# A change to a kernel

A Trainium2 kernel in Tile. Each change is traced through the code before it is run; then its result is given, and at the end why.

## The inputs

From the reference program:

~~~python
D_MODEL = 1024
BATCH = 1
SEQ = 512
DEPTH = 1
CTX_LEN = 256
GRID_W = 64
S5_WIDTH = 512
S5_GROUP = 16
S5_GROUPS = S5_WIDTH // S5_GROUP
S5_STATE = 64
S5_STEP_MIN = 1e-3
S5_STEP_MAX = 1e-1
N_DIR = 2
CONV_WIDTH = 512
CONV_K = 31
N_BRANCHES = 2
OFF_CONV = S5_WIDTH
OFF_GATE = S5_WIDTH + 2 * CONV_WIDTH
IN_COLS = OFF_GATE + N_BRANCHES * D_MODEL
N_GROUPS = 4
EXPERTS_PER_GROUP = 8
N_EXPERTS = N_GROUPS * EXPERTS_PER_GROUP
TOP_K = 2
D_EXPERT = D_MODEL // 4
N_MOD = 6
NORM_EPS = 1e-6
kernel_name = 'hybrid_s5_conformer_hmoe_dit'
~~~

The reference program's inputs, by name, type and shape:

~~~text
x: float32 [1, 512, 1024]
c: float32 [1, 1024]
ctx: float32 [1, 256, 1024]
c_ctx: float32 [1024]
w_ada: float32 [1, 1024, 6144]
b_ada: float32 [1, 6144]
g_mix: float32 [1, 1024]
g_ffn: float32 [1, 1024]
w_in: float32 [1, 1024, 3584]
s5_lam_re: float32 [1, 2, 32, 64]
s5_lam_im: float32 [1, 2, 32, 64]
s5_log_step: float32 [1, 2, 32]
s5_b_re: float32 [1, 2, 32, 64, 16]
s5_b_im: float32 [1, 2, 32, 64, 16]
s5_c_re: float32 [1, 2, 32, 16, 64]
s5_c_im: float32 [1, 2, 32, 16, 64]
s5_d: float32 [1, 512]
w_glu: float32 [1, 512, 1024]
w_a_out: float32 [1, 512, 1024]
conv_w: float32 [1, 31, 512]
conv_b: float32 [1, 512]
conv_ln_g: float32 [1, 512]
conv_ln_b: float32 [1, 512]
w_b_out: float32 [1, 512, 1024]
w_o: float32 [1, 1024, 1024]
w_route_group: float32 [1, 1024, 4]
b_route_group: float32 [1, 4]
w_route_expert: float32 [1, 1024, 32]
b_route_expert: float32 [1, 32]
w_exp_gate: float32 [1, 32, 1024, 256]
w_exp_up: float32 [1, 32, 1024, 256]
w_exp_down: float32 [1, 32, 256, 1024]
g_final: float32 [1024]
~~~

## The kernel

This version passes the check below. Parts that the changes do not touch are left out, as marked.

~~~python
import math
from contextlib import ExitStack
import concourse.bass as bass
import concourse.tile as tile
from concourse import mybir
from concourse._compat import with_exitstack
from concourse.masks import make_identity
F32 = mybir.dt.float32
F32R = mybir.dt.float32r
BF16 = mybir.dt.bfloat16
I32 = mybir.dt.int32
AF = mybir.ActivationFunctionType
# ... lines 13 to 29 left out
):
    nc = tc.nc
    V, S, G, T, SY = nc.vector, nc.scalar, nc.gpsimd, nc.tensor, nc.sync
    D = 1024
    L, LC = 512, 256
    NL = L + LC
    KD = D // 128
# ... lines 37 to 39 left out
    GB = 4
# ... lines 41 to 47 left out
    const = ctx.enter_context(tc.tile_pool(name="const", bufs=1))
    dram = ctx.enter_context(tc.tile_pool(name="dram", bufs=1, space=DRAM))
# ... lines 50 to 61 left out
    def ps_mm(name, p=128):
        return ps.tile([p, 512], F32, tag="mm", name=name, bufs=4)
    def ps_s5(name, p=128):
        return ps.tile([p, 512], F32, tag="s5", name=name, bufs=2)
    def ps_tp(name, p=128):
        return ps.tile([p, 512], F32, tag="tp", name=name, bufs=2)
# ... lines 68 to 76 left out
        V.tensor_tensor(o, a, b, op=op)
    def gtt(o, a, b, op):
        G.tensor_tensor(o, a, b, op=op)
    def gcopy(o, a):
        G.tensor_scalar(o, a, 1.0, 0.0, op0=ALU.mult, op1=ALU.add)
    ident = const.tile([128, 128], F32, name="ident")
# ... lines 83 to 93 left out
    SY.dma_start(out=cr[0:8], in_=c[0].rearrange("(k p) -> k p", p=128))
    SY.dma_start(out=cr[8:16], in_=c_ctx.rearrange("(k p) -> k p", p=128))
# ... lines 96 to 99 left out
    S5C = s5stack.enter_context(tc.tile_pool(name="s5c", bufs=1, side="right"))
    s5m = s5stack.enter_context(tc.tile_pool(name="s5m", bufs=1, side="right"))
# ... lines 102 to 105 left out
        S.dma_start(out=stp[64 * d:64 * d + 64, :], in_=s5_log_step[0, d:d + 1, :].to_broadcast([64, 32]))
    for i, src in enumerate((s5_lam_re, s5_lam_im)):
        S.dma_start(out=lam_n[:, i, :].rearrange("g (d p) -> g d p", d=2), in_=src[0].rearrange("d g p -> g d p"))
# ... lines 109 to 127 left out
        SY.dma_start(out=xt[:, 2 * h:2 * h + 2], in_=x[0, 256 * h:256 * h + 256].rearrange("(i p) d -> p i d", p=128))
# ... lines 129 to 131 left out
        SY.dma_start(out=raw, in_=w_in[0][:, 256 * i:256 * i + 256].rearrange("(k p) n -> p k n", p=128))
# ... lines 133 to 139 left out
        SY.dma_start(out=ctok[i], in_=ctx_in[0, 128 * i:128 * i + 128])
# ... lines 141 to 144 left out
        SY.dma_start(out=braw, in_=bs[0].rearrange("d g p c -> (d g) (p c)"))
# ... lines 146 to 155 left out
        SY.dma_start(out=dcol[32 * g:32 * g + CH], in_=s5_d[0].rearrange("(b g c) -> g c b", c=CH, g=GB)[g])
# ... lines 157 to 179 left out
        V.tensor_reduce(out=sel32.unsqueeze(2), in_=ident.rearrange("p (c s) -> p s c", c=4), axis=mybir.AxisListType.X, op=ALU.add)
# ... lines 181 to 234 left out
    turn = S5C.tile([128, 32, 24], F32, name="turn")
# ... lines 236 to 239 left out
    def cmul(tt, o_r, o_i, a_r, a_i, b_r, b_i, ta, tb, add=None):
        add = add or tt
# ... lines 242 to 255 left out
        S.activation(rho8, h1, AF.Exp, scale=8.0)
        V.tensor_tensor(th, lam[:, 1, :], stp, op=ALU.mult)
        V.tensor_scalar(kk, th, 1.0 / TWO_PI, MAGIC, op0=ALU.mult, op1=ALU.add)
        V.tensor_scalar(kk, kk, MAGIC, None, op0=ALU.subtract)
# ... lines 260 to 263 left out
        S.activation(h1, th, AF.Sin, scale=0.5)
        V.tensor_scalar(fr, th, 8.0 / TWO_PI, None, op0=ALU.mult)
        V.tensor_scalar(kk, fr, MAGIC, MAGIC, op0=ALU.add, op1=ALU.subtract)
        V.tensor_tensor(fr, fr, kk, op=ALU.subtract)
        V.tensor_copy(frh, fr)
        V.tensor_tensor(frl, fr, frh.bitcast(F32), op=ALU.subtract)
        V.tensor_tensor(h1, h1, h1, op=ALU.mult)
# ... lines 271 to 307 left out
        V.tensor_tensor(den, den, t1, op=ALU.add)
# ... lines 309 to 330 left out
        T.matmul(acc, lhsT=wh, rhs=ah, start=start, stop=False)
        T.matmul(acc, lhsT=wh, rhs=al, start=False, stop=False)
        T.matmul(acc, lhsT=wl, rhs=ah, start=False, stop=stop)
    def split(hi, lo, raw):
        S.activation(hi, raw, AF.Copy)
        V.tensor_tensor(lo, raw, hi.bitcast(F32), op=ALU.subtract)
# ... lines 337 to 342 left out
        SY.dma_start(out=raw, in_=w[:, c0:c0 + n].rearrange("(k p) n -> p k n", p=128))
# ... lines 344 to 361 left out
    with tc.manual_schedule(engines={mybir.EngineType.PE, mybir.EngineType.Activation, mybir.EngineType.DVE, mybir.EngineType.Pool}):
# ... lines 363 to 405 left out
        V.tensor_scalar(tb2, sin, MAGIC, MAGIC, op0=ALU.add, op1=ALU.subtract)
        V.tensor_tensor(sin, sin, tb2, op=ALU.subtract)
# ... lines 408 to 428 left out
        S.activation(cos, sin, AF.Sin, scale=math.pi)
        S.activation(sin, sin, AF.Sin, scale=2 * PI_IN)
        S.activation(cos, cos, AF.Square)
        c1, c2, cb = -2.0, 1.0, ones[:, 0:1]
        V.tensor_scalar(cos, cos, c1, c2, op0=ALU.mult, op1=ALU.add)
# ... lines 434 to 459 left out
        SY.dma_start(out=kd[b], in_=ks[:, 0:15])
# ... lines 461 to 472 left out
        S.activation(hf, pl_, AF.Identity, scale=gsc[:, k, 0:1], bias=mod[:, k, 0:1])
# ... lines 474 to 486 left out
    def uc_part(k, j):
        wh, wl = (a[:, k, :] for a in wu[j])
        pcx = puc[j // 2][:, j % 2, :]
        T.matmul(pcx, lhsT=wh, rhs=ch_[:, k, :], start=(k == 0 and j % 2 == 0), stop=False, skip_group_check=True)
        T.matmul(pcx, lhsT=wh, rhs=cl_[:, k, :], start=False, stop=False, skip_group_check=True)
        T.matmul(pcx, lhsT=wl, rhs=ch_[:, k, :], start=False, stop=(k == KD - 1), skip_group_check=True)
    ybuf = dram.tile([2 * L, D], F32, name="ybuf")
    zero = s5m.tile([64, TC, 128], F32, tag="ys", name="zero", bufs=1).rearrange("p t n -> p (t n)")
    G.memset(zero, 0.0)
    def y_zero(j):
        S.dma_start(out=ybuf.rearrange("(p a) d -> p a d", p=64)[:, 4 * j:4 * j + 4], in_=zero.unsqueeze(1).to_broadcast([64, 4, D]))
    MANM = {mybir.EngineType.PE, mybir.EngineType.Activation}
    with tc.manual_schedule(engines=MANM):
        KO = dict(PRE, cs=lambda: rms_sum(range(4, 6)), cr=lambda: rms_root(slice(4, 6)), cm=lambda: rms_scale(range(4, 6), True),
                  w1=lambda: split_wu(1), bc=s5_bc, bbar=s5_bbar)
        for k in range(KD):
# ... lines 503 to 509 left out
        for b in range(2):
            for nm, f in (("pa", s5_pa), ("vb", s5_vb), ("bd", s5_bd), ("pt", s5_pt), ("pv", s5_pv), ("pk", s5_pk)):
                KO[f"{nm}{b}"] = lambda b=b, f=f: f(b)
        def mml(j):
            mm(j, 2, ps_tp)
            if j in (4, 12):
                load_ada(j + 2, 2, [wraw("wa2")])
        for j in (4, 6, 12, 14):
            KO[f"mm{j}"] = lambda j=j: mml(j)
            KO[f"md{j}"] = lambda j=j: ada_mod(j, 2, mrs[j], ps_tp)
# ... lines 520 to 531 left out
        assert all(o[0:2] in ("pv", "pk", "pt", "vb", "pa", "bd") for o in set(KO) - done), set(KO) - done
    ud = dram.tile([4, 128, TC, NCH], F32, name="ud")
    for j in range(4):
        ub = (t4k("ub") if j < 2 else wp.tile([128, 1024], F32, tag="wx", name="ub2", bufs=2)).rearrange("p (t n) -> p t n", t=TC)
        S.activation(ub[:, ::-1, 32:96], pu[j].rearrange("p (c t) -> p t c", t=TC), AF.Copy)
# ... lines 537 to 539 left out
        SY.dma_start(out=ud[j], in_=ub)
    ysb = []
    uts = {}
    def s5_ut(b):
        if b < NB:
            uts[b] = s5m.tile([128, GB, NCH], F32, tag="ut", name="ut", bufs=2)
            SY.dma_start(out=uts[b], in_=ud[b // 2, 64 * (b % 2):64 * (b % 2) + 64].rearrange("(g q) t n -> (q t) g n", q=CH))
    def s5_in(b):
# ... lines 548 to 550 left out
        for i in range(2):
            for g in range(GB):
                for d in range(2):
                    T.matmul(pv[i][64 * d:64 * d + 64, g, :], lhsT=r["vt"][i][:, g, 64 * d:64 * d + 64], rhs=ut[:, g, ::1 - 2 * d], start=True, stop=True, skip_group_check=True)
# ... lines 555 to 564 left out
        S.copy(rh, rho8[:, GB * b:GB * b + GB].unsqueeze(2).to_broadcast([128, GB, NCH]))
# ... lines 566 to 569 left out
        st = [s5m.tile([128, GB, 64], F32, tag="sst", name=f"st{i}", bufs=4) for i in range(2)]
# ... lines 571 to 573 left out
        V.tensor_tensor(b1, sv[0], co, op=ALU.mult)
        V.tensor_tensor(b2, sv[1], si, op=ALU.mult)
        V.tensor_tensor(b3_, sv[0], si, op=ALU.mult)
        V.tensor_tensor(b4, sv[1], co, op=ALU.mult)
        for d in range(2):
            h = slice(64 * d, 64 * d + 64)
            ett('V')(st[0][h, :, ::1 - 2 * d], b1[h], b2[h], ALU.subtract)
            ett('G')(st[1][h, :, ::1 - 2 * d], b3_[h], b4[h], ALU.add)
        return ut, st
    def s5_read(b, ut, st):
        r = par_r.pop(b)
        pyt = ps_mm("py").rearrange("p (g n) -> p g n", g=GB)
        py = [pyt[64 * (g % 2):64 * (g % 2) + 64, g // 2, :] for g in range(GB)]
        for g2 in range(0, GB, 2):
            for i in range(2):
                for g in (g2, g2 + 1):
                    T.matmul(py[g], lhsT=st[i][:, g, :], rhs=r["cl"][i][:, g, 0:8, :].rearrange("p q h -> p (q h)"),
                             start=(i == 0), stop=False, skip_group_check=True)
            for g in (g2, g2 + 1):
                T.matmul(py[g], lhsT=ut[:, g, 32:96], rhs=r["m"][:, g, :], start=False, stop=True, skip_group_check=True)
# ... lines 594 to 600 left out
    def s5_out(j):
        pt = ps_tp("pt")
        for t in range(TC):
            T.transpose(pt[:, 64 * t:64 * t + 64], ysb[j][:, t, :], ident[0:64, 0:64])
        y = t2k("yt")
        S.activation(y.rearrange("p (c t) -> p c t", t=TC), pt.rearrange("p (t c) -> p c t", t=TC), AF.Copy)
        S.activation(yh[:, j, :], y, AF.Copy)
# ... lines 608 to 626 left out
    def z_split(t):
        if t < len(zt):
# ... lines 629 to 631 left out
            S.activation(zu[t][0], raw, AF.Copy)
            (G if t in ZPOOL else V).tensor_tensor(zu[t][1], raw, zu[t][0].bitcast(F32), op=ALU.subtract)
    def z_tile(t):
# ... lines 635 to 638 left out
        acc = ps_mm("zp")
        for k in range(KD):
            mm3(acc, w[0][:, k, :], w[1][:, k, :], hh[:, k, :], hl[:, k, :], k == 0, k == KD - 1)
# ... lines 642 to 645 left out
        sg = t2k("sg")
        S.activation(sg, acc, AF.Sigmoid)
        if kind == "b":
            jb = t // 4
            V.scalar_tensor_tensor(vp[jb][:, i, :, HALF:HALF + RW], sg.rearrange("p (r t) -> p r t", r=ROWS), 0.0,
                                   zp.pop().rearrange("p (r t) -> p r t", r=ROWS), op0=ALU.add, op1=ALU.mult)
        else:
            SY.dma_start(out=gd[2 * kind + i], in_=sg)
# ... lines 654 to 659 left out
    def conv_diag(j):
        for k0 in (0, 16):
            n = min(16, TAPS - k0)
            V.tensor_tensor(cdg[k0 // 16][:, 0:n], sel32.unsqueeze(1).to_broadcast([128, n, 32]), cwt[:, j, k0:k0 + n].unsqueeze(2).to_broadcast([128, n, 32]), op=ALU.mult)
    def conv_taps(j):
        src = vp[j // 2][:, j % 2]
        d = cdg
        banks = [ps_mm("cp0"), ps_mm("cp1"), ps_tp("cp2"), ps_tp("cp3")]
        for k in range(TAPS):
            c = 32 * (k % 4)
            for r in range(4):
                rs_ = slice(32 * r, 32 * r + 32)
                T.matmul(banks[r][c:c + 32], lhsT=d[k // 16][rs_, k % 16, :], rhs=src[rs_, :, k:k + RW], start=(k < 4), stop=(k >= TAPS - 4), skip_group_check=True)
# ... lines 673 to 675 left out
        for r in range(4):
            t = t2k("cpt")
            S.activation(t, banks[r], AF.Copy)
            cpart[j].append(t)
    def conv_sum(j):
        pc = ps_tp("pcv")
        for r, t in enumerate(cpart.pop(j)):
            T.matmul(pc[32 * r:32 * r + 32], lhsT=sel32, rhs=t, start=True, stop=True, skip_group_check=True)
# ... lines 684 to 687 left out
    adr = dram.tile([8, 512], F32, name="adr")
    araw, aacc, abg = {}, {}, {}
    def ada_load(m):
        if m < 32:
            n, q = divmod(m, 4)
            araw[m] = wp.tile([128, 2, 512], F32, tag="wx", name="wa3", bufs=2)
            SY.dma_start(out=araw[m], in_=w_ada[0][256 * q:256 * q + 256, 2048 + 512 * n:2560 + 512 * n].rearrange("(k p) n -> p k n", p=128))
    def ada_step(m):
# ... lines 696 to 700 left out
        if n in ADA_PE:
            pm = ps_tp("pma")
# ... lines 703 to 712 left out
        for i in range(2):
            k = 2 * q + i
            S.activation(raw[:, i], raw[:, i], AF.Copy, scale=condz[:, k, 8:9])
# ... lines 716 to 718 left out
    def ada_sum(n):
# ... lines 720 to 724 left out
        SY.dma_start(out=bg, in_=rows2(b_ada[0, 2048 + 512 * n:2560 + 512 * n]))
        pr = ps_tp("padr")
        T.matmul(pr[0:np_, 0:w], lhsT=lh, rhs=a[:, 0:w], start=True, stop=True)
        V.tensor_tensor(bg, pr[0:np_, 0:w], bg, op=ALU.add)
        if n in (4, 5):
            gf = t2k("adg", p=np_)[:, 0:w]
            SY.dma_start(out=gf, in_=rows2(g_ffn[0, 512 * (n - 4):512 * (n - 4) + 512]))
            V.scalar_tensor_tensor(bg, bg, 1.0, gf, op0=ALU.add, op1=ALU.mult)
        SY.dma_start(out=rows2(adr[n]), in_=bg)
    def gate_load(ct):
        t = t2k("gl")
        SY.dma_start(out=t, in_=gd[ct])
        return t
    at = [0]
    def ada(n):
        for _ in range(n):
            if at[0] % 4 == 2 and 2 < at[0] <= 32 + 2:
                ada_sum((at[0] - 2) // 4 - 1)
            if at[0] < 32:
                ada_step(at[0])
            at[0] += 1
# ... lines 746 to 753 left out
    with tc.manual_schedule(engines=MANM):
# ... lines 755 to 763 left out
        MID = {"R": lambda b: s5_read(b, *inp.pop(b)), "U": lambda b: s5_ut(b + 2), "P": lambda b: if_(s5_pa, b + 2), "a": lambda b: ada(1),
               "A": lambda b: zt_(3 * b + 3), "B": lambda b: zt_(3 * b + 4), "C": lambda b: zt_(3 * b + 5),
               "O": lambda b: s5_out(b // 2) if b % 2 else None, "D": lambda b: if_(s5_bd, b + 2), "b": lambda b: if_(s5_pv, b + 2),
               "k": lambda b: if_(s5_pk, b + 2), "V": lambda b: if_(s5_vb, b + 3), "T": lambda b: if_(s5_pt, b + 2), "I": lambda b: in_(b + 2)}
        M0 = {"s0": lambda: z_split(0), "s1": lambda: z_split(1), "z0": lambda: z_tile(0), "z1": lambda: z_tile(1), "z2": lambda: z_tile(2),
# ... lines 769 to 771 left out
        for o in (
                "s0 z0 pt1 s1 bd1 z1 i0 pv1 i1 vb2 pk1 z2"
# ... lines 774 to 784 left out
    NE, NGR = 32, 4
# ... lines 786 to 789 left out
    wr_t = mz.tile([128, KD, NLG], F32, name="wr_t")
    G.memset(wr_t, 0.0)
    SY.dma_start(out=wr_t[:, :, 0:4], in_=w_route_group[0].rearrange("(k p) n -> p k n", p=128))
    SY.dma_start(out=wr_t[:, :, 8:NLG], in_=w_route_expert[0].rearrange("(k p) n -> p k n", p=128))
    br_t = mz.tile([128, NLG], F32, name="br_t")
    G.memset(br_t, -3.0e38)
    SY.dma_start(out=br_t[:, 0:4], in_=b_route_group[0:1, :].to_broadcast([128, 4]))
    SY.dma_start(out=br_t[:, 8:NLG], in_=b_route_expert[0:1, :].to_broadcast([128, 32]))
# ... lines 798 to 801 left out
    G.affine_select(out=tri, in_=tri, pattern=[[1, 128]], compare_op=ALU.is_gt, fill=0.0, base=0, channel_multiplier=-1)
# ... lines 803 to 808 left out
    gcopy(pos, posf)
    h2d = dram.tile([L, D], F32, name="h2d")
    x1d = dram.tile([L, D], F32, name="x1d")
# ... lines 812 to 822 left out
    gl_ = [e3.tile([128, 4, L], F32R, tag="er", name=f"gl{i}") for i in range(2)]
# ... lines 824 to 827 left out
    def eraw(name):
# ... lines 829 to 832 left out
        if j < 3:
            return e1.tile([128, 2048], F32, tag="er", name=name)
        if j < 7:
            return e3.tile([128, 2048], F32, tag="er", name=name)
# ... lines 837 to 844 left out
        return mo_[0].tile([128, 2048], F32, tag="er", name=name, bufs=3)
    mo_ = []
    def part_load(src, q=SY):
# ... lines 848 to 858 left out
    EPG = NE // NGR
    DIR = tuple(range(EPG - 1, NE, EPG))
    ND = len(DIR)
    ORD = [x_ for x_ in range(NE) if x_ not in DIR] + list(DIR)
    eraws = {}
    def load_p(m, *a):
        if m < 3 * 32:
            e = m // 3
            eraws.setdefault(e, []).append(part_load((w_exp_gate, w_exp_up, w_exp_down)[m % 3][0, ORD[e]], *a))
# ... lines 868 to 871 left out
    pmu = ps_tp("pmu")
    for j in range(4):
        T.matmul(pmu, lhsT=ones, rhs=cacc[j // 2][:, j % 2], start=(j == 0), stop=(j == 3))
    mu = t2k("mu")
    S.activation(mu, pmu, AF.Copy, scale=1.0 / 512.0)
    pvr = ps_tp("pvr")
    for j in range(4):
        cj = cacc[j // 2][:, j % 2]
        V.tensor_tensor(cj, cj, mu, op=ALU.subtract)
        sq = t2k("sq")
        S.activation(sq, cj, AF.Square)
        T.matmul(pvr, lhsT=ones, rhs=sq, start=(j == 0), stop=(j == 3))
    rs = t2k("rs")
    S.activation(rs, pvr, AF.Sqrt, bias=eps, scale=1.0 / 512.0)
# ... lines 886 to 888 left out
        V.tensor_tensor(cj, cj, rs, op=ALU.mult)
        S.activation(cj, cj, AF.Silu, scale=col("ln_g", j), bias=col("ln_b", j))
    mh = post.tile([128, 8, L], F32R, tag="mh", name="mh")
    ml = post.tile([128, 8, L], F32R, tag="ml", name="ml")
    for jb in range(2):
        raw = wraw("wglu").rearrange("p (a k n) -> p a k n", a=2, k=4)
        for a in range(2):
            SY.dma_start(out=raw[:, a], in_=w_glu[0][:, 512 * a + 256 * jb:512 * a + 256 * jb + 256].rearrange("(k p) n -> p k n", p=128))
        u = [wunit(raw[:, a], f"glu{a}") for a in range(2)]
        for i in range(2):
            ada(1)
            pq = []
            for a in range(2):
                p_ = ps_mm("pglu")
                for k in range(4):
                    mm3(p_, u[a][0][:, k, 128 * i:128 * i + 128], u[a][1][:, k, 128 * i:128 * i + 128], yh[:, k, :], yl[:, k, :], k == 0, k == 3)
                pq.append(p_)
            sg = t2k("sgl")
            one, hf_ = 1.0, 0.5
            S.activation(sg, pq[1], AF.Tanh, scale=0.5)
            V.scalar_tensor_tensor(sg, sg, one, pq[0], op0=ALU.add, op1=ALU.mult)
            S.activation(gl_[0][:, 2 * jb + i, :], sg, AF.Copy, scale=hf_)
            V.scalar_tensor_tensor(gl_[1][:, 2 * jb + i, :], sg, hf_, gl_[0].bitcast(F32)[:, 2 * jb + i, :], op0=ALU.mult, op1=ALU.subtract)
    cy = xp.tile([128, 2, 4, L], F32R, tag="x16", name="cy")
    for j in range(4):
        cj = cacc[j // 2][:, j % 2]
        S.activation(cy[:, 0, j, :], cj, AF.Copy)
        V.tensor_tensor(cy[:, 1, j, :], cj, cy.bitcast(F32)[:, 0, j, :], op=ALU.subtract)
    acc = [modp.tile([128, 2048], F32, tag=t, name=f"acc_{t}") for t in ("ch", "cl")]
    def mod_load(h, r):
        SY.dma_start(out=acc[h][:, 1024 * r:1024 * r + 1024], in_=adr[4 * h + 2 * r:4 * h + 2 * r + 2].rearrange("(o n) d -> o (n d)", o=1).to_broadcast([128, 1024]))
# ... lines 920 to 922 left out
    for jb in range(2):
# ... lines 924 to 928 left out
        for i in range(4):
# ... lines 930 to 932 left out
            for u, ah, al in ((ua, gl_[0], gl_[1]), (ub_, cy[:, 0], cy[:, 1])):
                p_ = ps_mm("pab")
                w_h, w_l = u[i // 2]
                c0 = 128 * (i % 2)
                for k in range(4):
                    mm3(p_, w_h[:, k, c0:c0 + 128], w_l[:, k, c0:c0 + 128], ah[:, k, :], al[:, k, :], k == 0, k == 3)
                pq.append(p_)
# ... lines 940 to 944 left out
            S.activation(mh[:, ct, :], m1, AF.Copy, scale=hf_)
            V.scalar_tensor_tensor(ml[:, ct, :], m1, hf_, mh.bitcast(F32)[:, ct, :], op0=ALU.mult, op1=ALU.subtract)
    ada(35 - at[0])
    for h, r in ((0, 1), (1, 0)):
        mod_load(h, r)
    def logits(plog, src, hf):
        ph = ps_tp("ph")
        for k in range(4):
            T.transpose(ph[:, 128 * k:128 * k + 128], src[:, 128 * k:128 * k + 128], ident)
        ht = t2k("ht")
        S.activation(ht, ph, AF.Copy)
# ... lines 956 to 970 left out
    def route(i):
        rsi = rs2[:, i:i + 1]
        V.tensor_tensor(rsi, ss2[:, i, 0:1], ss2[:, i, 1:2], op=ALU.add)
        S.activation(rsi, rsi, AF.Sqrt, bias=eps, scale=1.0 / D)
        V.reciprocal(rsi, rsi)
        h2 = xgt[i]
        V.scalar_tensor_tensor(h2, h2, rsi, sh2, op0=ALU.mult, op1=ALU.add)
# ... lines 978 to 982 left out
        V.max(out=mxs[:, i, 0], in_=lg[:, 0:8])
        V.max_index(out=mi[:, 0:8], in_max=mxs[:, i, 0], in_values=lg[:, 0:8])
# ... lines 985 to 987 left out
        m3 = lambda t: t.rearrange("p (g e) -> p g e", g=NGR)
        V.tensor_tensor(m3(mlg), m3(lg[:, 8:NLG]), neg.unsqueeze(2).to_broadcast([128, NGR, 8]), op=ALU.add)
        V.max(out=mxs[:, i, 1], in_=mlg)
        V.max_index(out=mi[:, 8:16], in_max=mxs[:, i, 1], in_values=mlg)
        V.tensor_copy(ex[:, i, :], mi[:, 8:10])
        a2 = ab[:, i, 0:2, :]
        V.tensor_tensor(a2, io128[:, 0:NE].unsqueeze(1).to_broadcast([128, 2, NE]), ex[:, i, :].unsqueeze(2).to_broadcast([128, 2, NE]), op=ALU.is_equal)
        V.tensor_tensor(ab[:, i, 2, :], ab[:, i, 0, :], ab[:, i, 1, :], op=ALU.add)
        prk = ps_tp("prk")
        for j in range(i + 1):
            T.matmul(prk[:, 0:NE], lhsT=(onesb if j < i else tri), rhs=ab[:, j, 2, :], start=(j == 0), stop=(j == i))
        for a in range(2):
            V.tensor_tensor(rv[:, i, :, a, :], a2, pos[:, i, :, a].unsqueeze(2).to_broadcast([128, 2, NE]), op=ALU.mult)
        rt = sc_[:, 40:104].rearrange("p (q e) -> p q e", q=2)
        V.tensor_tensor(rt, a2, prk[:, 0:NE].unsqueeze(1).to_broadcast([128, 2, NE]), op=ALU.mult)
        V.tensor_reduce(out=rk[:, i, :].unsqueeze(2), in_=rt, axis=mybir.AxisListType.X, op=ALU.add)
        V.tensor_tensor(oh[:, i], io128.unsqueeze(1).to_broadcast([128, 2, 128]), rk[:, i, :].unsqueeze(2).to_broadcast([128, 2, 128]), op=ALU.is_equal)
    xr = xp.tile([128, 4, D], F32, tag="x16", name="xr")
    SY.dma_start(out=xr, in_=x[0].rearrange("(i p) d -> p i d", p=128))
    for hf in range(2):
# ... lines 1008 to 1011 left out
        for q in range(2):
            raw = wraw("wo").rearrange("p (k n) -> p k n", k=4)
            SY.dma_start(out=raw, in_=w_o[0][512 * q:512 * q + 512, 512 * hf:512 * hf + 512].rearrange("(k p) n -> p k n", p=128))
            for r_ in range(2):
                uo.append(wunit(raw[:, 2 * r_:2 * r_ + 2, :], f"wo{r_}", 2 * q + r_))
        def wo_mm(po, i, k):
# ... lines 1018 to 1021 left out
            T.matmul(po, lhsT=mh[:, k, ts_], rhs=w_l[:, k % 2, :], start=False, stop=(k == KD - 1))
# ... lines 1023 to 1028 left out
        if hf == 0:
            pos_ = [ps_mm("po") for i in range(4)]
            for k in range(KD):
# ... lines 1032 to 1036 left out
        else:
            for i in range(4):
                route_half(i, 0)
                po = ps_mm("po")
                for k in range(KD):
                    wo_mm(po, i, k)
                wo_out(po, i)
                G.dma_start(out=x1d[128 * i:128 * i + 128], in_=xr[:, i, :])
                route_half(i, 1)
                if i > 0:
                    route(i - 1)
            route(3)
    poststack.close()
    smstack.close()
    mo = ctx.enter_context(tc.tile_pool(name="mo", bufs=2, side="right", reuse_waits="tile"))
    mz2 = ctx.enter_context(tc.tile_pool(name="mz2", bufs=1, side="right", reuse_waits="tile"))
# ... lines 1053 to 1068 stand in the diff
    G.iota(tok, pattern=[[128, NT]], base=0, channel_multiplier=1, allow_small_or_imprecise_dtypes=True)
    def weights():
        d = mz2.tile([128, NT, 8], F32, name="wd")
        V.tensor_tensor(d[:, :, 0:4], lgs[:, :, 0:4], mxs[:, :, 0, 0:1].to_broadcast([128, NT, 4]), op=ALU.subtract)
        V.tensor_tensor(d[:, :, 4:5], mxs[:, :, 1, 1:2], mxs[:, :, 1, 0:1], op=ALU.subtract)
        S.activation(d[:, :, 0:5], d[:, :, 0:5], AF.Exp)
        V.tensor_reduce(out=d[:, :, 5:6], in_=d[:, :, 0:4], axis=mybir.AxisListType.X, op=ALU.add)
        V.scalar_tensor_tensor(d[:, :, 6:7], d[:, :, 4:5], 1.0, d[:, :, 5:6], op0=ALU.add, op1=ALU.mult)
        V.reciprocal(pw[:, :, 0:1], d[:, :, 6:7])
        V.tensor_tensor(pw[:, :, 1:2], pw[:, :, 0:1], d[:, :, 4:5], op=ALU.mult)
    BIG = 100000.0
    def indices(pt, p, n, name):
        em = mz2.tile([128, 2, n], F32, tag="ixe", name=name + "_e", bufs=1)[0:p]
        t = mz2.tile([128, 2, n], F32, tag="ixs", name=name + "_s", bufs=1)[0:p]
        V.tensor_copy(t, pt)
# ... lines 1084 to 1086 left out
        ix = mz2.tile([p, 2, n], I32, tag="ix" + name, name=name)
        V.tensor_copy(ix[:, 1], em[:, 1])
        V.tensor_scalar(em[:, 0], em[:, 1], float(L), -float(L), op0=ALU.is_ge, op1=ALU.mult)
        V.tensor_tensor(ix[:, 0], em[:, 0], em[:, 1], op=ALU.add)
        if name == "tb":
            pq = ps_tp("pixh")
            for a in range(2):
                for c in range(2):
                    T.matmul(pq[64 * c:64 * c + 64, n * a:n * a + n], lhsT=ident[:, 64 * a:64 * a + 64], rhs=em[:, 1], start=True, stop=True, skip_group_check=True)
            V.tensor_scalar(ixh.rearrange("p a e -> p (a e)"), pq[:, 0:2 * n], 2.0, cofs, op0=ALU.mult, op1=ALU.add)
        return ix
    ixh = mz2.tile([128, 2, NE], I32, name="ixh")
    pt = ps_tp("ptab")
    n = 0
    for i in range(NT):
        for q in range(2):
# ... lines 1103 to 1108 stand in the diff
    cnt = mz2.tile([1, 5, NE], F32, name="cnt")
    V.tensor_copy(cnt[:, 0], pcnt[0:1, 0:NE])
    SIZES = (16, 32, 48, 64, 96, 128)
    size = mz2.tile([1, NE], I32, name="size")
    V.tensor_scalar(cnt[:, 1], cnt[:, 0], float(SIZES[0]), None, op0=ALU.is_gt)
    for n_ in SIZES[1:-1]:
        V.scalar_tensor_tensor(cnt[:, 1] if n_ < SIZES[-2] else size, cnt[:, 0], float(n_), cnt[:, 1], op0=ALU.is_gt, op1=ALU.add)
    V.tensor_scalar(cnt[:, 2], cnt[:, 0], 128.0, None, op0=ALU.is_gt)
# ... lines 1117 to 1122 stand in the diff
    def gather(xg, idx):
        G.indirect_dma_start(out=xg, out_offset=None, in_=h2d, in_offset=bass.IndirectOffsetOnAxis(ap=idx, axis=0),
                             bounds_check=L - 1, oob_is_err=False)
# ... lines 1126 to 1158 stand in the diff
            for c in range(2):
                T.matmul(pd[a][H[c]], lhsT=at[:, 128 * k + 64 * a:128 * k + 64 * a + 64], rhs=r[2][k][:, 512 * c:512 * c + 512],
                         start=(k == 0), stop=(k == 1), skip_group_check=True)
    def new_y():
        return mo.tile([128, D], F32, tag="ye", name="ye", bufs=2)
    def tile_y(pd):
        y = new_y()
        for a in range(2):
            V.tensor_tensor(y[:, 512 * a:512 * a + 512], pd[a], gt2h, op=ALU.mult)
        return y
    EN = mybir.EngineType
    BYC = "a count of tokens"
    more = {}
    def by_size(e, f, lo=0, hi=len(SIZES)):
        if hi - lo == 1:
            return [f(SIZES[lo])]
        mid = (lo + hi) // 2
        with tc.If(more[e] > mid - 1) as big:
            r = by_size(e, f, mid, hi)
# ... lines 1178 to 1188 stand in the diff
                                    in_=y[:, 512 * a:512 * a + 512], in_offset=None, bounds_check=4 * L - 1, oob_is_err=False)
    def halves(size_, f):
        r = [f(0)]
        with tc.If(size_ > SIZES.index(64)):
            r.append(f(1))
        return r
    def scatter_e(e, y):
        ins = halves(more[e], lambda a: scatter_h(e, a, y))
        for i_ in ins:
# ... lines 1198 to 1211 stand in the diff
            V.tensor_tensor(row[:, 1], row[:, 0], io128[0:1, 0:NE], op=ALU.mult)
            V.tensor_tensor(row[:, 2], row[:, 0], cnt[:, 4], op=ALU.mult)
            V.tensor_reduce(out=itr[:, 1:3].unsqueeze(2), in_=row[:, 1:3, :], axis=mybir.AxisListType.X, op=ALU.add)
            V.scalar_tensor_tensor(itr[:, 2:3], itr[:, 2:3], -1.0, itr[:, 0:1], op0=ALU.mult, op1=ALU.add)
            V.tensor_scalar(itr[:, 2:3], itr[:, 2:3], 1.0, 128.0, op0=ALU.add, op1=ALU.mult)
            eid = mz2.tile([1, 1], I32, name="eid")
            V.tensor_copy(eid, itr[:, 1:2])
            pbb = ps_tp("pbb")
            T.matmul(pbb[:, 0:2], lhsT=ones[0:1, :], rhs=itr[:, 1:3], start=True, stop=True)
            eb = mz2.tile([128, 2], F32, name="eb")
            V.tensor_copy(eb, pbb[:, 0:2])
            pt = ps_tp("ptg")
            n = 0
            for i in range(NT):
                for q in range(2):
                    g8 = mz2.tile([128, 8], F32, tag="g8", name="g8", bufs=2)
                    V.tensor_scalar(g8[:, 0:1], ex[:, i, q:q + 1], eb[:, 0:1], None, op0=ALU.is_equal)
                    V.tensor_tensor(g8[:, 1:2], rk[:, i, q:q + 1], eb[:, 1:2], op=ALU.subtract)
                    og = mz2.tile([128, 128], BF16, tag="og", name="og", bufs=2)
                    V.tensor_scalar(og, io128, g8[:, 1:2], None, op0=ALU.is_equal)
                    rg = mz2.tile([128, 2], BF16, tag="rg", name="rg", bufs=2)
                    V.tensor_scalar(rg, pos[:, i, q, :], g8[:, 0:1], None, op0=ALU.mult)
                    T.matmul(pt[:, 0:2], lhsT=og, rhs=rg, start=(n == 0), stop=(n == 2 * NT - 1))
                    n += 1
            ixg = indices(pt[:, 0:2].unsqueeze(2), 128, 1, "tg")
            er = nc.values_load(eid[0:1, 0:1], engines=[EN.SP], min_val=0, max_val=NE - 1, skip_runtime_bounds_check_because=BYC)
            ws = [w[0, bass.ds(er, 1)].rearrange("e d n -> (e d) n") for w in (w_exp_gate, w_exp_up, w_exp_down)]
            def w_part(q):
                t = mo.tile([128, 2048], F32, tag="er", name="gw", bufs=3)[:, 0:1024]
                if q < 4:
                    v = t.rearrange("p (k a n) -> p k a n", k=2, a=2)
                    for a in range(2):
                        SY.dma_start(out=v[:, :, a, :], in_=ws[a][256 * q:256 * q + 256].rearrange("(k p) n -> p k n", p=128))
                else:
                    SY.dma_start(out=t, in_=ws[2][128 * (q - 4):128 * (q - 4) + 128])
                return t
# ... lines 1248 to 1254 stand in the diff
                    T.transpose(pt[:, 128 * k:128 * k + 128], xg[:, 512 * h + 128 * k:512 * h + 128 * k + 128], ident)
                S.activation(xt_[:, 512 * h:512 * h + 512], pt, AF.Copy)
            pgg = ps_mm("peg")
            for q in range(4):
                t = w_part(q)
                for k in range(2 * q, 2 * q + 2):
                    T.matmul(pgg, lhsT=xt_[:, 128 * k:128 * k + 128], rhs=t[:, 512 * (k % 2):512 * (k % 2) + 512], start=(k == 0), stop=(k == KD - 1))
            sg = mo.tile([128, 512], F32, tag="sge", name="sge", bufs=2)[:, 0:256]
            S.activation(sg, pgg[:, 0:256], AF.Silu)
            V.tensor_tensor(sg, pgg[:, 256:512], sg, op=ALU.mult)
            pa = ps_tp("pat")
            for k in range(2):
                T.transpose(pa[:, 128 * k:128 * k + 128], sg[:, 128 * k:128 * k + 128], ident)
# ... lines 1268 to 1273 stand in the diff
                    T.matmul(pd[h], lhsT=at_[:, 128 * k:128 * k + 128], rhs=t[:, 512 * h:512 * h + 512], start=(k == 0), stop=(k == 1))
            yg = new_y()
            for h in range(2):
                V.tensor_tensor(yg[:, 512 * h:512 * h + 512], pd[h], gt2[:, 512 * h:512 * h + 512], op=ALU.mult)
            scattered.append(scatter(ixg[:, 1], yg))
            V.tensor_scalar(itr[:, 0:1], itr[:, 0:1], 1.0, None, op0=ALU.add)
    own = {}
    x1s, yrs, ids = [], [], {}
    ssf = mz2.tile([128, 2, 12], F32, name="ssf")
# ... lines 1283 to 1287 left out
    def after_all(ld):
        for p_ in scattered:
            tc.add_manual_dep(ins_of(ld), ins_of(p_).name, mybir.DependencyInfo(mybir.DependencyClass.Sync, mybir.DependencyReason.DATA), reason="results of every expert")
# ... lines 1291 to 1293 left out
    def last_tables():
        pwt = mz2.tile([128, 2, NE], F32, tag="ixs", name="pwt", bufs=1)[:, 0].rearrange("p (q i c w) -> p q i c w", q=2, i=NT, c=2)
        sp = mz2.tile([128, 2, NE], F32, tag="ixe", name="sp", bufs=1)
        for q in range(2):
            for w in range(2):
                V.tensor_copy(pwt[:, q, :, :, w], pw[:, :, (q + w) % 2:(q + w) % 2 + 1].to_broadcast([128, NT, 2]))
            SY.dma_start(out=bass.AP(pwd.tensor, pwd.offset + 4 * L * q, [[4, 128], [512, NT], [1, 4]]), in_=pwt[:, q].rearrange("p i c w -> p i (c w)"))
        f = sp[:, 0, 0:24].rearrange("p (k a j) -> p k a j", k=3, a=2)
        own["ix"] = mz2.tile([128, 3, 2, ND], I32, name="lix")
        V.tensor_copy(f[:, 0], ixh[:, :, EPG - 1:NE:EPG])
        V.tensor_scalar(f[:, 1], f[:, 0], float(2 * L), float(2 * L), op0=ALU.is_ge, op1=ALU.mult)
        V.tensor_tensor(f[:, 2], f[:, 0], f[:, 1], op=ALU.subtract)
        V.tensor_copy(own["ix"][:, 1], f[:, 2])
        V.tensor_tensor(f[:, 2], f[:, 2], f[:, 1], op=ALU.subtract)
        V.tensor_scalar(f[:, 2], f[:, 2], float(2 * L), None, op0=ALU.add)
        V.tensor_copy(own["ix"][:, 2], f[:, 2])
        V.tensor_copy(own["ix"][:, 0], f[:, 0])
        d = sp[:, 1, 0:16].rearrange("p (k i q) -> p k i q", k=2, i=NT)
        V.tensor_scalar(d[:, 0], ex, float(DIR[0]), None, op0=ALU.is_equal)
        for x_ in DIR[1:]:
            V.scalar_tensor_tensor(d[:, 0], ex, float(x_), d[:, 0], op0=ALU.is_equal, op1=ALU.add)
# ... lines 1315 to 1317 left out
        ids["t"] = mz2.tile([128, NT], I32, name="bix")
        V.tensor_copy(ids["t"], d[:, 0, :, 0])
    def last_loads():
        for h in range(2):
            t = eraw("x1").rearrange("p (i d) -> p i d", i=2)
            SY.dma_start(out=t, in_=x1d[256 * h:256 * h + 256].rearrange("(i p) d -> p i d", p=128))
# ... lines 1324 to 1326 left out
        SY.dma_start(out=own["gf"], in_=g_final.rearrange("(o d) -> o d", o=1).to_broadcast([128, D]))
        for c_ in range(2):
            SY.dma_start(out=own["gfh"][H[c_]], in_=g_final[512 * c_:512 * c_ + 512].rearrange("(o d) -> o d", o=1).to_broadcast([64, 512]))
    def own_get(src, dst, k, j, rows):
        def one(a):
            return G.indirect_dma_start(out=dst[:, a], out_offset=None, in_=src, in_offset=bass.IndirectOffsetOnAxis(ap=own["ix"][:, k, a, j:j + 1], axis=0),
                                        bounds_check=rows - 1, oob_is_err=False)
        return halves(own["n"][j], one)
    def own_alloc():
        own["n"] = [nc.values_load(size[0:1, x_:x_ + 1], engines=[EN.Pool], min_val=0, max_val=len(SIZES) - 1, skip_runtime_bounds_check_because=BYC) for x_ in DIR]
        own["w"] = mz2.tile([128, ND, 2, 2], F32, name="lw")
# ... lines 1338 to 1355 left out
    def own_sum(j, pd):
        for a in range(2):
            b, t = own["b"][j][:, a], own["y"][j][:, a]
            V.scalar_tensor_tensor(t, pd[a], own["w"][:, j, a, 0:1], gt2h, op0=ALU.mult, op1=ALU.mult)
# ... lines 1360 to 1362 left out
    def roots(g):
        lo, hi = GRP[g]
        d = slice(hi - (4 if g == 0 else 2), hi)
        for c in range(2):
            V.tensor_copy(ssf[H[c], 1, d], ssf[H[1 - c], 0, d])
        V.tensor_tensor(ssf[:, 0, d], ssf[:, 0, d], ssf[:, 1, d], op=ALU.add)
        S.activation(ssf[:, 1, lo:hi], ssf[:, 0, lo:hi], AF.Sqrt, bias=eps, scale=1.0 / D)
# ... lines 1370 to 1373 left out
    def no_order(ins):
        for i_ in ins:
            for p_ in stored:
                tc.declare_no_dep(ins_of(i_), ins_of(p_), reason="rows of different tokens")
        stored.extend(ins)
    def own_out(j):
# ... lines 1380 to 1382 left out
        def one(a):
            return G.indirect_dma_start(out=half_rows(out[0]), out_offset=bass.IndirectOffsetOnAxis(ap=own["ix"][:, 1, a, j:j + 1], axis=0), in_=b[:, a], in_offset=None,
                                        bounds_check=2 * L - 1, oob_is_err=False)
        no_order(halves(own["n"][j], one))
    def last_rows():
        for i in range(NT):
            t = eraw("yr").rearrange("p (q d) -> p q d", q=2)
            yb = bass.AP(ybuf.tensor, ybuf.offset + 128 * i * D, [[D, 128], [L * D, 2], [1, D]])
            after_all(SY.dma_start(out=t, in_=yb))
            yrs.append(t)
    def last_scale(i):
        S.activation(yrs[i][:, 0], yrs[i][:, 0], AF.Copy, scale=pw[:, i, 0:1])
    def last_mix(i):
        y = yrs[i][:, 0]
        V.scalar_tensor_tensor(y, yrs[i][:, 1], pw[:, i, 1:2], y, op0=ALU.mult, op1=ALU.add)
        gtt(x1s[i], x1s[i], y, ALU.add)
    def last_sum(i):
        S.activation(yrs[i][:, 1], x1s[i], AF.Square, accum_out=ssf[:, 0, BC[i]:BC[i] + 1])
    def last_out(i):
        V.scalar_tensor_tensor(x1s[i], x1s[i], ssf[:, 1, BC[i]:BC[i] + 1], own["gf"], op0=ALU.mult, op1=ALU.mult)
# ... lines 1403 to 1432 stand in the diff
                    last_mix(i)
            if e == NE - 1:
                for i in (0, 1):
                    last_sum(i)
            if e == NE:
                recip(0)
                for i in (0, 1):
                    last_out(i)
                for j in (0, 1):
                    own_out(j)
            if e > 0:
                at = tile_at(sg)
            if e == NE - 1:
                roots(0)
                last_sum(2)
# ... lines 1448 to 1459 stand in the diff
                if e < NE:
                    own_base(e - 1 - NE + ND)
# ... lines 1462 to 1467 stand in the diff
                weights()
                last_tables()
            if e == NE - 6:
                last_loads()
            if e == NE - 5:
                own_alloc()
                for j in range(ND):
                    own_rows(j)
            if e == NE - 4:
                last_rows()
                for j in range(ND):
# ... lines 1479 to 1513 left out
~~~

## The check

Each version is built for the chip and then run in the instruction-level simulator with its race detector on. The run must end, and the outputs must be finite and agree with the reference within bounds. A version can fail by a data race, a semaphore race, a deadlock, NaN or inf, wrong values, a read of memory that it has not written, or a refusal by the build. The simulator fills memory that was never written with NaN and refuses most reads of bytes that still belong to an earlier tile. Tile gives a tile its slot at its first write; tiles of one tag take their slots in the order in which the code first writes them, while other ready work may be reordered; a deadlock over slots is found when the kernel is built.

## Change 1, to the kernel above

~~~diff
--- before.py
+++ after.py
@@ -1053,16 +1053,14 @@
     mo_.append(mo)
     for m in range(7, 13):
         load_p(m)
-    NXG = 2
-    gt2 = mo.tile([128, D], F32, name="gt2", tag="gt2", bufs=1)
-    SY.dma_start(out=gt2, in_=adr[6:8].rearrange("(o n) d -> o (n d)", o=1).to_broadcast([128, D]))
     gt2h = mo.tile([128, 512], F32, name="gt2h", tag="gt2h", bufs=1)
     cofs = mz2.tile([128, 1], F32, name="cofs")
     for c_ in range(2):
-        gcopy(gt2h[64 * c_:64 * c_ + 64], gt2[64 * c_:64 * c_ + 64, 512 * c_:512 * c_ + 512])
+        SY.dma_start(out=gt2h[64 * c_:64 * c_ + 64], in_=adr[6 + c_:7 + c_].to_broadcast([64, 512]))
         G.memset(cofs[64 * c_:64 * c_ + 64], float(c_))
-    xgs = [mo.tile([128, D], F32, name=f"xg{j}", tag=f"xg{j}", bufs=1) for j in range(NXG)]
-    for a_ in xgs:
+    xgs = [mo.tile([128, D], F32, name=f"xg{j}", tag=f"xg{j}", bufs=1) for j in range(3)]
+    xws = [mo.tile([128, D], F32, name=f"xw{j}", tag=f"xw{j}", bufs=1) for j in range(2)]
+    for a_ in xgs + xws:
         G.memset(a_, 0.0)
     pw = mz2.tile([128, NT, 2], F32, name="pw")
     tok = mz2.tile([128, NT], F32, name="tok")
@@ -1103,6 +1101,8 @@
             T.matmul(pt[:, 0:2 * NE], lhsT=oh[:, i, q, :], rhs=rv[:, i, q].rearrange("p a e -> p (a e)"), start=(n == 0), stop=(n == 2 * NT - 1))
             n += 1
     ix = indices(pt[:, 0:2 * NE].rearrange("p (a e) -> p a e", a=2), 128, NE, "tb")
+    ixw = mz2.tile([64, NE], I32, name="ixw")
+    V.tensor_copy(ixw, ix[64:128, 0])
     pcnt = ps_s5("pcnt")
     for i in range(NT):
         T.matmul(pcnt[0:1, 0:NE], lhsT=onesb[:, 0:1], rhs=ab[:, i, 2, :], start=(i == 0), stop=(i == NT - 1))
@@ -1117,6 +1117,16 @@
     for b in range(2, NT):
         V.scalar_tensor_tensor(cnt[:, 2], cnt[:, 0], 128.0 * b, cnt[:, 2], op0=ALU.is_gt, op1=ALU.add)
     V.tensor_tensor_scan(cnt[:, 3], onesf1, cnt[:, 2], 0.0, op0=ALU.mult, op1=ALU.add)
+    som = mo.tile([128, D], F32, tag="ye", name="som", bufs=2)[0:1, 0:2 * NE + 8].rearrange("p (i e) -> p i e", i=2)
+    some = mz2.tile([1, NE + 1], I32, name="some")
+    V.memset(som, 0.0)
+    s0, s1 = som[:, 0], som[:, 1]
+    c64 = cnt[:, 0].rearrange("p (g e) -> p g e", g=NGR)
+    V.tensor_scalar(s0[:, 1:1 + NE - ND].rearrange("p (g e) -> p g e", g=NGR), c64[:, :, 0:EPG - 1], 64.0, None, op0=ALU.is_gt)
+    V.tensor_scalar(s0[:, 1 + NE - ND:1 + NE], c64[:, :, EPG - 1], 64.0, None, op0=ALU.is_gt)
+    V.tensor_tensor(s1[:, 0:NE + 2], s0[:, 0:NE + 2], s0[:, 1:NE + 3], op=ALU.add)
+    V.tensor_copy(some, s1[:, 0:NE + 1])
+    V.tensor_tensor(some[:, 1:NE:2], s1[:, 1:NE:2], s1[:, 3:NE + 2:2], op=ALU.add)
     ngen = mz2.tile([1, 1], I32, name="ngen")
     V.tensor_copy(ngen, cnt[:, 3, NE - 1:NE])
     V.tensor_tensor(cnt[:, 4], cnt[:, 3], cnt[:, 2], op=ALU.subtract)
@@ -1126,33 +1136,34 @@
     def scatter(idx, y):
         return G.indirect_dma_start(out=ybuf, out_offset=bass.IndirectOffsetOnAxis(ap=idx, axis=0), in_=y, in_offset=None,
                              bounds_check=2 * L - 1, oob_is_err=False)
-    def tile_x(xg, st, h):
-        pt = ps_tp("pxt").rearrange("p (k s) -> p k s", k=4)
-        for k in range(4):
-            T.transpose(pt[:, k, :], xg[:, 4 * h + k:D:8], ident)
-        if h:
-            V.tensor_copy(st[:, 4:8], pt)
-        else:
-            S.activation(st[:, 0:4], pt, AF.Copy)
-    def new_st():
-        return mo.tile([128, KD, 128], F32, tag="st", name="st")
+    def turn(xg, pts):
+        for h in range(2):
+            for k in range(4):
+                T.transpose(pts[h][:, 128 * k:128 * k + 128], xg[:, 4 * h + k:D:8], ident)
+    def turned(xg, pts):
+        S.activation(xg[:, 0:512], pts[0], AF.Copy)
+        V.tensor_copy(xg[:, 512:1024], pts[1])
+    def pxts():
+        return [ps_tp(f"pxt{h}") for h in range(2)]
     H = [slice(64 * c, 64 * c + 64) for c in range(2)]
-    def tile_gu(pg, st, r, a):
+    def tile_gu(pg, e, r, a):
+        st = (xws[e // 2 % 2] if a else xgs[e // 2 % 3]).rearrange("p (k s) -> p k s", k=KD)
         for k in range(KD):
             for c in range(2):
-                T.matmul(pg[H[c], 256 * a:256 * a + 256], lhsT=st[:, k, H[a]], rhs=r[c][k // 4][:, 256 * (k % 4):256 * (k % 4) + 256], start=(k == 0), stop=(k == KD - 1), skip_group_check=True)
+                T.matmul(pg[H[c], 256 * a:256 * a + 256], lhsT=st[:, k, H[e % 2]], rhs=r[c][k // 4][:, 256 * (k % 4):256 * (k % 4) + 256], start=(k == 0), stop=(k == KD - 1), skip_group_check=True)
     def tile_act(pg):
         sg = mo.tile([128, 512], F32, tag="sge", name="sge", bufs=2)
         S.activation(sg[64:128], pg[0:64], AF.Silu)
-        V.tensor_tensor(sg[64:128], pg[64:128], sg[64:128], op=ALU.mult)
+        for k in range(2):
+            V.tensor_tensor(sg[H[k], k:512:2], pg[64:128, k:512:2], sg[64:128, k:512:2], op=ALU.mult)
         return sg
     def tile_at(sg):
-        pa = ps_tp("pat")[:, 0:256]
-        for k in range(2):
-            for a in range(2):
-                T.transpose(pa[:, 128 * k + 64 * a:128 * k + 64 * a + 64], sg[64:128, 256 * a + k:256 * a + 256:2], ident[64:128, 64:128])
+        for a in range(2):
+            for k in range(2):
+                T.transpose(pas[k][:, 64 * a:64 * a + 64], sg[H[k], 256 * a + k:256 * a + 256:2], ident[H[k], H[k]])
         at = mo.tile([128, 256], F32, tag="at", name="at", bufs=1)
-        S.activation(at, pa, AF.Copy)
+        S.activation(at[:, 0:128], pas[0][:, 0:128], AF.Copy)
+        V.tensor_copy(at[:, 128:256], pas[1][:, 0:128])
         return at
     def tile_down(pd, at, r, a):
         for k in range(2):
@@ -1178,11 +1189,19 @@
         with big.Else():
             r += by_size(e, f, lo, mid)
         return r
+    def load_size(e, eng):
+        x_ = ORD[e]
+        return nc.values_load(size[0:1, x_:x_ + 1], engines=[eng], min_val=0, max_val=len(SIZES) - 1, skip_runtime_bounds_check_because=BYC)
     def gather_e(e):
         if e < NE:
-            x_ = ORD[e]
-            more[e] = nc.values_load(size[0:1, x_:x_ + 1], engines=[EN.Pool], min_val=0, max_val=len(SIZES) - 1, skip_runtime_bounds_check_because=BYC)
-            by_size(e, lambda n: gather(xgs[e % NXG][0:n], ix[0:n, 0, x_:x_ + 1]))
+            more[e] = load_size(e, EN.Pool)
+            p0 = 64 * (e % 2)
+            by_size(e, lambda n: gather(xgs[e // 2 % 3][p0:p0 + n], ix[0:n, 0, ORD[e]:ORD[e] + 1]), 0, SIZES.index(64) + 1)
+    def gather_w(e):
+        if e < NE:
+            p0 = 64 * (e % 2)
+            with tc.If(more[e] > SIZES.index(64)):
+                gather(xws[e // 2 % 2][p0:p0 + 64], ixw[0:64, ORD[e]:ORD[e] + 1])
     scattered = []
     def scatter_h(e, a, y):
         return G.indirect_dma_start(out=ybuf.rearrange("r (c n) -> (r c) n", c=2), out_offset=bass.IndirectOffsetOnAxis(ap=ixh[:, a, ORD[e]:ORD[e] + 1], axis=0),
@@ -1198,14 +1217,16 @@
             for p_ in scattered:
                 tc.declare_no_dep(i_.ins if hasattr(i_, "ins") else i_, p_.ins if hasattr(p_, "ins") else p_, reason="rows of different experts")
         scattered.extend(ins)
-    for e in range(NXG):
+    for e in range(4):
         gather_e(e)
+    for e in range(3):
+        gather_w(e)
     itr = mz2.tile([1, 4], F32, name="itr")
     V.memset(itr, 0.0)
     n_gen = nc.values_load(ngen[0:1, 0:1], min_val=0, max_val=4, skip_runtime_bounds_check_because=BYC)
     with tc.If(n_gen > 0):
         with tc.For_i(0, n_gen, 1):
-            row = mz2.tile([1, 3, NE], F32, name="grow")
+            row = mo.tile([128, 512], F32, tag="sge", name="grow", bufs=2)[0:1, 0:3 * NE].rearrange("p (i e) -> p i e", i=3)
             V.tensor_scalar(row[:, 0], cnt[:, 4], itr[:, 0:1], None, op0=ALU.is_le)
             V.tensor_scalar(row[:, 1], cnt[:, 3], itr[:, 0:1], None, op0=ALU.is_gt)
             V.tensor_tensor(row[:, 0], row[:, 0], row[:, 1], op=ALU.mult)
@@ -1248,7 +1269,7 @@
             xg = mo.tile([128, D], F32, tag="ye", name="xgg", bufs=2)
             G.memset(xg, 0.0)
             gather(xg, ixg[:, 0])
-            xt_ = new_st().rearrange("p k s -> p (k s)")
+            xt_ = new_y()
             for h in range(2):
                 pt = ps_tp("pxt")
                 for k in range(4):
@@ -1268,6 +1289,8 @@
             at_ = mo.tile([128, 256], F32, tag="at", name="atg", bufs=1)
             S.activation(at_, pa[:, 0:256], AF.Copy)
             pd = [ps_mm("ped0"), ps_mm("ped1")]
+            gt2 = mo.tile([128, 2048], F32, tag="er", name="gw", bufs=3)[:, 0:1024]
+            SY.dma_start(out=gt2, in_=adr[6:8].rearrange("(o n) d -> o (n d)", o=1).to_broadcast([128, D]))
             for k in range(2):
                 t = w_part(4 + k)
                 for h in range(2):
@@ -1403,30 +1426,35 @@
         no_order([G.indirect_dma_start(out=out[0], out_offset=bass.IndirectOffsetOnAxis(ap=ids["t"][:, i:i + 1], axis=0), in_=x1s[i], in_offset=None,
                                        bounds_check=L - 1, oob_is_err=False)])
     MAN = {EN.PE, EN.Activation, EN.DVE}
-    st, wide = {}, {}
-    def load_wide(e):
-        if e < NE:
-            wide[e] = nc.values_load(size[0:1, ORD[e]:ORD[e] + 1], engines=[EN.PE], min_val=0, max_val=len(SIZES) - 1, skip_runtime_bounds_check_because=BYC)
+    def second(e, last, gu, nxt):
+        t = nc.values_load(some[0:1, e:e + 1], engines=[EN.PE], min_val=0, max_val=4, skip_runtime_bounds_check_because=BYC)
+        with tc.If(t > 0):
+            for x_, f in ((e - 1, last), (e, gu)):
+                if f:
+                    with tc.If(load_size(x_, EN.PE) > SIZES.index(64)):
+                        f()
+            if nxt:
+                nxt()
     pgs = [ps_s5(f"peg{i}") for i in range(2)]
     pd = [ps_mm(f"ped{i}") for i in range(2)]
+    pas = [ps_mm(f"pat{i}") for i in range(2)]
     with tc.manual_schedule(engines=MAN):
         for t in pgs + pd:
             V.memset(t, 0.0)
-        load_wide(0)
-        st[0] = new_st()
-        for h in range(2):
-            tile_x(xgs[0], st[0], h)
+        for xs_ in (xgs, xws):
+            pts = pxts()
+            turn(xs_[0], pts)
+            turned(xs_[0], pts)
         for m in range(13, 17):
             load_p(m, S)
         for m in range(17, 19):
             load_p(m)
         for e in range(NE + 1):
-            gather_e(e + NXG)
+            gather_e(e + 4)
             if e > 0:
                 sg = tile_act(pgs[(e - 1) % 2])
             if e < NE:
-                halves(wide[e], lambda a: tile_gu(pgs[e % 2], st[e], eraws[e], a))
-            load_wide(e + 1)
+                tile_gu(pgs[e % 2], e, eraws[e], 0)
             if e in (NE - 2, NE - 1):
                 for i in (0, 1) if e == NE - 2 else (2, 3):
                     last_scale(i)
@@ -1448,12 +1476,20 @@
             if e == NE:
                 last_sum(3)
                 roots(1)
-            if e + 1 < NE:
-                st[e + 1] = new_st()
-                for h in range(2):
-                    tile_x(xgs[(e + 1) % NXG], st[e + 1], h)
+            nxt = e % 2 == 1 and e + 2 < NE
+            p_ = (e + 1) // 2
+            if nxt:
+                pts = pxts()
+                turn(xgs[p_ % 3], pts)
+                turned(xgs[p_ % 3], pts)
+                pts = pxts()
             if e > 0:
-                halves(wide[e - 1], lambda a: tile_down(pd, at, eraws[e - 1], a))
+                tile_down(pd, at, eraws[e - 1], 0)
+            second(e, (lambda: tile_down(pd, at, eraws[e - 1], 1)) if e > 0 else None,
+                   (lambda: tile_gu(pgs[e % 2], e, eraws[e], 1)) if e < NE else None,
+                   (lambda: turn(xws[p_ % 2], pts)) if nxt else None)
+            if nxt:
+                turned(xws[p_ % 2], pts)
             if 0 < e <= NE - ND:
                 scatter_e(e - 1, tile_y(pd))
             if e > NE - ND:
@@ -1462,6 +1498,7 @@
                 own_sum(e - 1 - NE + ND, pd)
                 if e == NE - 1:
                     own_base(ND - 1)
+            gather_w(e + 3)
             for m in range(3 * e + 19, 3 * e + 22):
                 load_p(m)
             if e == 1:
~~~

### Trace

1. The hunks.
- 1053: `gt2` and `NXG` go. `gt2h` is loaded from `adr[6 + c_]`. Three `xg` and two `xw` tiles, zeroed; tag `st` goes.
- 1103: `ixw` is a copy of `ix[64:128, 0]`.
- 1117: `som` (tag `ye`), `some`.
- 1126: `turn`/`turned` transpose in place; `tile_gu` takes `H[e % 2]`; `tile_act` splits over both halves of `sg`; `tile_at` uses `pas`.
- 1178: `load_size`, `gather_e` into a half tile, `gather_w`.
- 1198, 1248, 1268: four and three early gathers; `row` in tag `sge`, `xt_` in `ye`, `gt2` in `er`.
- 1403, 1448, 1462: `second`, `pas` (tag `mm`), a turn on odd e, `gather_w(e + 3)`.

2. Space. Per partition in `mo`: `gt2` (4096 bytes) and `st` (2 × 4096) go, three tiles of 4096 come: net 0. In `mz2`, `ixw` adds 128 bytes, `some` about 160, `grow` frees 384. PSUM: `mm` holds `pd` (2) and `pas` (2) of 4 slots, `s5` holds `pgs`, `tp` the two `pxts`. The `pas` slots are first written after the general loop. Whether code after the expert loop calls `ps_mm` is left out.

3. `gt2h[H[c_]]` gets `adr[6 + c_]`, the 512 values the old copy took from `gt2`. `ixw` is a one-input copy from partition 64 to 0; `roots` crosses halves likewise, and the start-partition check concerns two inputs.

4. `some`. `som` is 72 floats, two rows of 36, all zeroed. `s0[1 + e]` is the wide flag of ordered expert e: columns 1:29 hold 4 × 7 non-`DIR` experts, 29:33 the `DIR` ones, matching `ORD`. `s1[e] = s0[e] + s0[e+1]` for e below 34, reading up to column 34. For odd e, `s1[e] + s1[e+2]` covers experts e-1 to e+2; both slices have 16 elements (1..31, 3..33). The maximum is 4, equal to `max_val=4`. `second` reads `some[e]` up to 32, inside 33 columns. So the `xws` turn at odd e runs whenever expert e+1 or e+2 is wide.

5. General loop slots. `ye` (2): `xg`, `xt_`, then `yg`; `xg` is last read by the transposes, so `yg` gets its slot. `sge` (2): `row`, `sg`. `er` (3): parts 0 to 3, `gt2`, parts 4, 5; `gt2` is held to the end and the parts use the other two. No cycle.

6. `xgs` rotation. Experts 0,1 → `xgs[0]`, 2,3 → `xgs[1]`. At e=0 `gather_e(4)` writes `xgs[2][0:n]`; e=1 fills its upper half and turns `xgs[1]`. At e=2 `gather_e(6)` writes `xgs[0]`, last read by `tile_gu` at e=1, and the wide half reads `xws`. Pair p is gathered at e=2p-4, 2p-3, turned at 2p-1, read at 2p, 2p+1. The last turn: e=29, `p_`=15, `xgs[0]`, experts 30, 31. `by_size(..., 0, 4)` gives 64 rows for `more` above 2, so p0 + n ≤ 128. Rows not gathered keep finite transposed data of an older pair.

7. `xws` rotation. Experts 0,1 → `xws[0]`, 2 → `xws[1]` before the loop; `gather_w(3)` ends e=0, before the turn of `xws[1]` at e=1. `gather_w(4)` ends e=1, after `second(1)` read `xws[0]` for expert 1. `gather_w(5)` at e=2, turn at e=3. The order holds to e=28, `gather_w(31)`; `more[e + 3]` was loaded a trip earlier.

8. Is `pgs` complete when `tile_act` reads it? Half 0 and, inside `second(e)`, half 1 are written in trip e; the read is at e+1. The a=1 `start=True` clears only bits of a finished group. `tile_down` a=1 precedes `tile_y(pd)`.

9. `tile_act`. For k=0 the output is `sg[0:64, 0::2]`, the inputs a PSUM operand and `sg[64:128, 0::2]`; for k=1 the write is in place on odd columns. One PSUM input, one SBUF input, both from partition 64. `tile_at` reads even columns of partitions 0:64 and odd columns of 64:128, exactly those written, so the unwritten half-columns are never read. `at[:, 128k + 64a]` keeps its layout.

10. PSUM banks in `tile_at`. The Trainium skill, "PSUM — Partial Sum Buffer", warns that TensorE writes from different row tiles into one bank collide. Row tile k=0 writes `pas[0]`, k=1 writes `pas[1]`: two live tiles, two banks. ScalarE reads `pas[0]`, VectorE `pas[1]`; `turned` splits `pts[0]` and `pts[1]` the same way. In `turned`, the ScalarE write of `xg[:, 0:512]` overlaps the strided reads of all eight transposes, a write-after-read on one tile that Tile orders.

11. The second `pts`. Under `if nxt:` the code takes a fresh `pts = pxts()` for `xws`. Its only writer is `turn(xws[p_ % 2], pts)`, passed as `nxt` and called inside `with tc.If(t > 0):`. The reader, `if nxt: turned(xws[p_ % 2], pts)`, stands outside that block and runs on every odd e up to 29. What does it read when `t` is 0?

12. In that case no instruction writes the new `pxt0`, `pxt1` at run time. With `bufs=2` on `tp`, their banks are those the first `pts` of the same trip just used, so the bytes are finite and on the chip would only fill an unused `xws`. They belong to the earlier tile, though, and the simulator refuses such a read. The passing code met the same need for `pgs` and `pd`, whose halves are conditional, with `V.memset(t, 0.0)`; the new `pts` has no such line, and `turn` before the loop covers only its own pair of tiles.

13. Is `t` ever 0 at an odd e? 512 tokens × 2 choices over 32 experts average 32 per expert. The sum of all counts is 1024, so at most 15 experts exceed 64. All fifteen windows of four experts must hold a wide one to avoid the case, which needs about eight well-placed wide experts. Routing is by drawn weights, so this is improbable; e=1, experts 0 to 3 in `ORD`, is the likely first place: `S.activation(xg[:, 0:512], pts[0], AF.Copy)`.

14. What could alter this? Tile gives the slot at the first write, here an instruction in an `If` that only PE enters, with `nc.values_load(..., engines=[EN.PE])`. How the builder hands over a slot and settles semaphores for a skipped branch is something the Trainium skill does not say. If ownership passes at build-time placement, the stale read is accepted and nothing uses the data. The nested PE-only branches resemble the old `halves(wide[e], ...)`, but those wrote tiles already cleared outside the branch.

15. Weighing. Indices, slots, banks and space close in steps 2 to 10. The one open fault is the unconditional `turned(xws[p_ % 2], pts)` reading PSUM tiles whose writes are skipped when `some[e]` is 0, met on any schedule once the routing is light. The forecast is a refused read of another tile's bytes; a pass is the next likeliest result, a build refusal or deadlock over the slot taken in a branch a distant third.

Verdict before the run: it reads memory that it has not written, or goes out of bounds (chance of passing: 36 in 100).

### Result

The version read memory that it had not written, or went out of bounds.

~~~text
RuntimeError: Attempt to read data for psum tensor pxt0_5371 (id: 245) accessed memory that's potentially conflicting with
  - pxt0_5359 (line 67, id: 243)
~~~

## Trying a fix

Steps 11 and 12 found it: `pxt0_5371` (id 245) is the `xws` turn's tile, `pxt0_5359` (id 243, the `ps_tp` line 67) the earlier one. The repair must write both fresh `pts` unconditionally before `second`, as `pgs` and `pd` are; every other printed conditional output has such a write.

~~~diff
--- before.py
+++ after.py
@@ -1484,4 +1484,6 @@
                 turned(xgs[p_ % 3], pts)
                 pts = pxts()
+                for a_ in pts:
+                    V.memset(a_, 0.0)
             if e > 0:
                 tile_down(pd, at, eraws[e - 1], 0)
~~~

Each new `pxt` tile now takes its slot at an unconditional VectorE write after both reads of the first pair. A taken branch overwrites the zeros; a skipped one copies finite zeros into an `xws` that no wide expert reads. No space is added, and no wait cycle shows: `tile_down` at `a` = 0 needs neither tile. The remaining risk is a race or wrong values elsewhere in the change that the early stop hid. Chance of passing: 80 in 100.

The patched version passed the check.

The run bears out the patch: every read of the second `pts` now follows a write to that tile. The patched version was not run on a chip. It removes the refused read. The value of that read reached no output, so by the code the memsets satisfy the check and change no result. The try's "must" is too strong: a `turned` that runs only where `turn` has run would meet the rule too, though that was not run. Both memsets run on each odd `e` up to 29 and the `xws` transposes wait for them, even when the branch is taken. "every other printed conditional output" claims too much: the memsets of the tiles `own_get` fills are in left-out lines. No hunk was tested alone.

## Why change 1 failed

The rule is the check's: most reads of bytes that still belong to an earlier tile are refused, and this one was. Before the change `tile_x` wrote and read its `ps_tp` tile outside any branch, so no skipped write could matter.

By the code only the checker objects (chip not run): the bytes are finite transposes, and `tile_gu` reads that `xws` only for a wide expert e+1 or e+2, which makes `some[e]` positive.

The trace in hindsight. Steps 11 and 12 decided it, and they hold.

The result settles step 14: the kernel builds, and a skipped write leaves the bytes with the earlier tile. It also settles step 13: `some[e]` is 0 on at least one odd trip. Step 13's "e=1" was a guess. Step 2 left the use of `ps_mm` after the expert loop to left-out lines, and step 3 leaned partly on `roots` in the passing code; the patched version alters neither place and passes. The trace named no second fault, and none showed.

To carry over. When a change puts a tile's writer inside `tc.If` and leaves its reader outside, check that on every path to the reader a write has reached those bytes through that same tile first. An unconditional write ahead of the branch gives this, and so does a reader that runs only where the writer has run. A fresh `tile()` of a rotating tag starts without such a write, even when its slot holds finite data.
